# A change to a kernel

A Trainium2 kernel in Tile. Each change is traced through the code before it is run; then its result is given, and at the end why.

## The inputs

From the reference program:

~~~python
D_MODEL = 1024
BATCH = 1
SEQ = 512
DEPTH = 1
CHUNK = 64
D_MIX = D_MODEL
D_RNN = D_MIX // 2
RNN_BLOCKS = 8
RNN_BLOCK = D_RNN // RNN_BLOCKS
CONV_WIDTH = 4
RG_C = 8.0
N_HEADS = 8
HEAD_DIM = 64
D_ATTN = N_HEADS * HEAD_DIM
IDX_HEADS = 8
IDX_DIM = 64
TOPK_KEYS_MAX = 256
Q_BLOCK = 128
N_EXPERTS = 32
TOPK_EXPERTS = 4
D_FF = D_MODEL
SWIGLU_ALPHA = 1.702
SWIGLU_LIMIT = 7.0
MOE_BLOCK = 256
EPS = 1e-6
IN_SPLITS = [D_RNN, D_RNN, D_ATTN, D_ATTN, D_ATTN, IDX_HEADS * IDX_DIM, IDX_DIM, IDX_HEADS]
D_IN = sum(IN_SPLITS)
kernel_name = "hybrid_rglru_dsa_moe_adaln"
_drawn_inputs = setup_inputs
def setup_inputs(seed: int = 0) -> dict:
    key = jax.random.key(seed)
    ks = jax.random.split(key, 26)
    f32 = jnp.float32
    L = DEPTH
    def nrm(k, shape, scale):
        return jax.random.normal(k, shape, f32) * scale
    a_c = jax.random.uniform(ks[12], (L, D_RNN), f32, 0.81, 0.998)
    sig = a_c ** (1.0 / RG_C)
    return {
        "x": nrm(ks[0], (BATCH, SEQ, D_MODEL), 1.0),
        "c": nrm(ks[1], (BATCH, D_MODEL), 1.0),
        "w_ada": nrm(ks[2], (L, D_MODEL, 6 * D_MODEL), 0.5 * D_MODEL ** -0.5),
        "b_ada": nrm(ks[3], (L, 6 * D_MODEL), 0.02),
        "norm1_g": 1.0 + nrm(ks[4], (L, D_MODEL), 0.02),
        "w_in": nrm(ks[5], (L, D_MODEL, D_IN), D_MODEL ** -0.5),
        "conv_w": nrm(ks[6], (L, CONV_WIDTH, D_RNN), CONV_WIDTH ** -0.5),
        "conv_b": nrm(ks[7], (L, D_RNN), 0.02),
        "w_rg_a": nrm(ks[8], (L, RNN_BLOCKS, RNN_BLOCK, RNN_BLOCK), RNN_BLOCK ** -0.5),
        "b_rg_a": nrm(ks[9], (L, D_RNN), 0.02),
        "w_rg_x": nrm(ks[10], (L, RNN_BLOCKS, RNN_BLOCK, RNN_BLOCK), RNN_BLOCK ** -0.5),
        "b_rg_x": nrm(ks[11], (L, D_RNN), 0.02),
        "lru_lambda": jnp.log(sig) - jnp.log1p(-sig),
        "q_norm_g": 1.0 + nrm(ks[13], (L, HEAD_DIM), 0.02),
        "k_norm_g": 1.0 + nrm(ks[14], (L, HEAD_DIM), 0.02),
        "kidx_norm_g": 1.0 + nrm(ks[15], (L, IDX_DIM), 0.02),
        "rg_out_g": 1.0 + nrm(ks[16], (L, D_RNN), 0.02),
        "attn_out_g": 1.0 + nrm(ks[17], (L, D_ATTN), 0.02),
        "w_out": nrm(ks[18], (L, D_MIX, D_MODEL), D_MIX ** -0.5),
        "norm2_g": 1.0 + nrm(ks[19], (L, D_MODEL), 0.02),
        "w_router": nrm(ks[20], (L, D_MODEL, N_EXPERTS), D_MODEL ** -0.5),
        "b_router": nrm(ks[21], (L, N_EXPERTS), 0.01),
        "w1": nrm(ks[22], (L, N_EXPERTS, D_MODEL, 2 * D_FF), D_MODEL ** -0.5),
        "b1": nrm(ks[23], (L, N_EXPERTS, 2 * D_FF), 0.02),
        "w2": nrm(ks[24], (L, N_EXPERTS, D_FF, D_MODEL), D_FF ** -0.5),
        "b2": nrm(ks[25], (L, N_EXPERTS, D_MODEL), 0.02),
    }
def setup_inputs(seed=0):
    import zlib
    import numpy as np
    out = dict(_drawn_inputs(seed))
    spreads = {}
    factors = {'norm1_g': 3.487,
     'conv_b': 3.69,
     'b_rg_a': 8.0,
     'b_rg_x': 8.0,
     'q_norm_g': 8.0,
     'k_norm_g': 8.0,
     'kidx_norm_g': 4.812,
     'rg_out_g': 8.0,
     'attn_out_g': 8.0,
     'norm2_g': 3.954,
     'b_router': 7.618,
     'b1': 8.0,
     'b2': 43.744}
    for name, (base, spread) in spreads.items():
        noise = np.random.default_rng([zlib.crc32(name.encode()), seed]).standard_normal(out[name].shape)
        drawn = base * np.exp(spread * noise) if base else spread * noise
        out[name] = __import__('jax').numpy.asarray(drawn.astype(out[name].dtype))
    for name, factor in factors.items():
        out[name] = (out[name] * factor).astype(out[name].dtype)
    return out
~~~

## The kernel

This version passes the check below.

~~~python
from contextlib import ExitStack
import concourse.bass as bass
import concourse.tile as tile
from concourse import mybir
from concourse._compat import with_exitstack
F32 = mybir.dt.float32
F32R = mybir.dt.float32r
BF = mybir.dt.bfloat16
I32 = mybir.dt.int32
AF = mybir.ActivationFunctionType
OP = mybir.AluOpType
AX = mybir.AxisListType
PSUM = bass.MemoryType.PSUM
DRAM = bass.MemoryType.DRAM
S, D, H, HD, E, FF = 512, 1024, 8, 64, 32, 1024
NT = S // 128
KD = D // 128
EPS = 1e-6
NEG = -1.0e30
GONE = -3.0e38
LIMIT = 7.0
GLU_MAX = 6.9999532
CAP = 128
ARENA = 191
SLOT = 16
MAGIC = float(0x5F1FFFF9)
def at(ap, off, dims):
    return bass.AP(tensor=ap.tensor, offset=ap.offset + off, ap=dims)
@with_exitstack
def layer(ctx, tc, x, c, w_ada, b_ada, norm1_g, w_in, conv_w, conv_b, w_rg_a, b_rg_a, w_rg_x, b_rg_x,
          lru_lambda, q_norm_g, k_norm_g, kidx_norm_g, rg_out_g, attn_out_g, w_out, norm2_g,
          w_router, b_router, w1, b1, w2, b2, out, dbg=None):
    nc = tc.nc
    V, A, T, G = nc.vector, nc.scalar, nc.tensor, nc.gpsimd
    dbg = dbg or {}
    def dump(name, t):
        if name in dbg:
            nc.gpsimd.dma_start(dbg[name], t)
    const = ctx.enter_context(tc.tile_pool(name="const", bufs=1))
    dram = ctx.enter_context(tc.tile_pool(name="dram", bufs=1, space=DRAM))
    psp = ctx.enter_context(tc.tile_pool(name="psp", bufs=1, space=PSUM))
    base = (nc.sbuf_usable_end - ARENA * 1024) // 1024 * 1024
    views = {}
    h2_d = dram.tile([S, D], F32, name="h2_d")
    mod_d = dram.tile([4, D], F32, name="mod_d")
    out_rows = out[0]
    bk = [psp.tile([128, 512], F32, name=f"bank{i}") for i in range(8)]
    turn = {}
    def bank(*which):
        n = turn[which] = turn.get(which, -1) + 1
        return bk[which[n % len(which)]]
    def mem(kb, *shape, dt=F32):
        n = 1
        for d in shape:
            n *= d
        key = (kb, n, dt)
        if key not in views:
            assert kb * 1024 % 32 == 0 and kb * 1024 + n * (2 if dt == BF else 4) <= ARENA * 1024
            views[key] = nc.alloc_sbuf_tensor_at(f"mem{len(views)}", [128, n], dt, offset=base + int(kb * 1024)).ap()
        v = views[key]
        if len(shape) > 1:
            names = "abcd"[:len(shape)]
            v = v.rearrange(f"p ({' '.join(names)}) -> p {' '.join(names)}", **dict(zip(names, shape)))
        return v
    def pair(kb, blocks, n, per, src):
        step = per * n / 256
        raw = [mem(kb + step * j, per, n) for j in range(blocks // per)]
        for j, t in enumerate(raw):
            src(t, slice(j * per, j * per + per))
        return raw, [mem(kb + step * j, per, n, dt=F32R) for j in range(blocks // per)]
    R = [SLOT * i for i in range(7)]
    hh, hl = mem(R[5], KD, S, dt=F32R), mem(R[6], KD, S, dt=F32R)
    qiT = mem(R[3], H, S, dt=F32R)
    zq, zk = mem(R[3], NT, 512), mem(R[3] + 8, NT, 512)
    yR, yT = mem(R[4], 4, S), mem(R[4] + 8, 4, S)
    zv = mem(112, NT, 512)
    kiwi = mem(120, NT, HD + H)
    whi_at = (121.125, 131.375)
    wrt, cs32 = mem(139.375, KD, E), mem(140.375, KD, 32)
    xn = mem(141.625, NT, D)
    xr_gx = mem(141.625, 8, S + 3)
    xrp, gx = xr_gx[:, 0:4, :], xr_gx[:, 4:8, 0:S]
    kih, kil = mem(157.75, S, dt=F32R), mem(159.75, S, dt=F32R)
    kds = mem(161.75, S)
    rls = [mem(165.75 + 2 * j, S) for j in range(2)]
    masks = mem(169.75, 1280)
    mask = [masks[:, 64 * i * (i + 1):64 * (i + 1) * (i + 2)] for i in range(NT)]
    kh = mem(141.625, H, S, dt=F32R)
    kl = mem(161.75, 4, S, dt=F32R)
    qT = mem(174.75, H, S, dt=F32R)
    Ps = [mem(121.125 + 2 * j, S) for j in range(4)]
    PTs = [mem(129.125 + 2 * j, 4, 128) for j in range(4)]
    part = mem(R[6], NT, D)
    g1r, A2r, sh2r, h2 = [mem(R[0] + 4 * j, D) for j in range(4)]
    sqB = mem(137.125, 4, 128)
    x2T = mem(157.75, KD, 128)
    jp = mem(187, 128, dt=I32)
    G.iota(jp, pattern=[[1, 128]], base=0, channel_multiplier=-1)
    ident = const.tile([128, 128], F32)
    V.tensor_scalar(ident, jp, 0.0, None, op0=OP.is_equal)
    later = const.tile([128, 128], BF)
    V.tensor_scalar(later, jp, 0.0, None, op0=OP.is_gt)
    onesb = const.tile([128, 128], BF)
    V.memset(onesb, 1.0)
    ones = const.tile([128, 1], F32)
    V.memset(ones, 1.0)
    slots = const.tile([128, 128], BF)
    G.iota(slots, pattern=[[1, 128]], base=0, channel_multiplier=0, allow_small_or_imprecise_dtypes=True)
    pcol = const.tile([128, 1], F32)
    G.iota(pcol, pattern=[[0, 1]], base=0, channel_multiplier=1, allow_small_or_imprecise_dtypes=True)
    fold = const.tile([128, E], F32)
    V.tensor_add(fold, ident[:, 0:32], ident[:, 32:64])
    V.tensor_add(fold, fold, ident[:, 64:96])
    V.tensor_add(fold, fold, ident[:, 96:128])
    g2r = const.tile([128, D], F32)
    def rstd_of(ss, n, name, t=None):
        if t is None:
            t = const.tile([128, 3, ss.shape[-1]], F32, name=name)
        v, y, q = t[:, 0], t[:, 1], t[:, 2]
        V.tensor_scalar(v, ss, 1.0 / n, EPS, op0=OP.mult, op1=OP.add)
        yi = y.bitcast(I32)
        V.tensor_scalar(yi, v.bitcast(I32), 1, None, op0=OP.logical_shift_right)
        V.tensor_scalar(yi, yi, -1.0, MAGIC, op0=OP.mult, op1=OP.add)
        for a, b in ((0.703952253, 0.703952253 * 2.38924456), (0.5, 1.5), (0.5, 1.5)):
            V.scalar_tensor_tensor(q, y, -a, v, op0=OP.mult, op1=OP.mult)
            V.tensor_mul(q, q, y)
            V.scalar_tensor_tensor(y, q, b, y, op0=OP.add, op1=OP.mult)
        return y
    def hilo(hi, lo, src, sub=None):
        A.copy(hi, src)
        (sub or V).tensor_sub(lo, src, hi)
    def mm3(p, ah, al, bh, bl, k, n):
        T.matmul(p, ah, bh, start=(k == 0), stop=False)
        T.matmul(p, al, bh, start=False, stop=False)
        T.matmul(p, ah, bl, start=False, stop=(k == n - 1))
    nc.sync.dma_start(xn, x[0].rearrange("(i p) d -> p i d", p=128))
    cc = const.tile([128, KD], F32)
    nc.scalar.dma_start(cc, at(c, 0, [[KD, 128], [1, KD]]))
    bcols = const.tile([128, 3, KD], F32)
    nc.scalar.dma_start(bcols[:, 0, :], at(b_ada, D, [[KD, 128], [1, KD]]))
    nc.scalar.dma_start(bcols[:, 1, :], at(b_ada, 0, [[KD, 128], [1, KD]]))
    nc.scalar.dma_start(bcols[:, 2, :], at(norm1_g, 0, [[KD, 128], [1, KD]]))
    wa_v = w_ada[0].rearrange("(p k) n -> p k n", k=KD)
    wi_v = w_in[0].rearrange("(p k) n -> p k n", k=KD)
    ada = [mem(R[3 + j], 4, D) for j in range(4)]
    def load_ada(v, k, n):
        t = ada[2 * (1 - v) + k // 4]
        nc.sync.dma_start(t[:, k % 4:k % 4 + n], wa_v[:, k:k + n, v * D:(v + 1) * D])
    load_ada(1, 0, 4)
    load_ada(1, 4, 4)
    load_ada(0, 0, 4)
    sv = mem(188, 128)[0:43]
    r0 = 0
    for src, n in ((conv_w, 16), (conv_b, 4), (b_rg_a, 4), (b_rg_x, 4), (lru_lambda, 4), (rg_out_g, 4), (attn_out_g, 4)):
        nc.scalar.dma_start(sv[r0:r0 + n, :], at(src, 0, [[128, n], [1, 128]]))
        r0 += n
    for src in (q_norm_g, k_norm_g, kidx_norm_g):
        nc.scalar.dma_start(sv[r0:r0 + 1, :], at(src, 0, [[0, 1], [0, 2], [1, 64]]))
        r0 += 1
    def load_vki(t, ks):
        nc.sync.dma_start(t[:, :, 0:256], wi_v[:, ks, 2304:2560])
        nc.sync.dma_start(t[:, :, 256:328], wi_v[:, ks, 3072:3144])
    def load_in(kb, c0, n=512):
        return pair(kb, KD, n, 2, lambda t, ks: nc.sync.dma_start(t, wi_v[:, ks, c0:c0 + n]))
    def part_of(t, a, b):
        return [v[:, :, a:b] for v in t[0]], [v[:, :, a:b] for v in t[1]]
    ss = const.tile([128, NT], F32)
    for i in range(NT):
        A.activation(mem(R[0] + 4 * i, D), xn[:, i, :], AF.Square, accum_out=ss[:, i:i + 1])
    w_vki = pair(R[2], KD, 328, 2, load_vki)
    for k in range(4, 8):
        load_ada(0, k, 1)
    w_qi = load_in(R[0], 2560)
    w_xr = load_in(R[1], 0)
    cs = const.tile([128, KD], F32)
    A.activation(cs, cc, AF.Tanh, scale=0.5)
    V.scalar_tensor_tensor(cs, cs, 1.0, cc, op0=OP.add, op1=OP.mult)
    V.tensor_scalar(cs32, cs[:, :, None].to_broadcast([128, KD, 32]), 0.5, None, op0=OP.mult)
    svt = const.tile([128, 43], F32)
    p0 = bank(7)
    T.transpose(p0[:, :43], sv, ident[:43, :43])
    V.tensor_copy(svt, p0[:, :43])
    V.tensor_scalar(svt[:, 20:28], svt[:, 20:28], 0.5, None, op0=OP.mult)
    cw = lambda j, b: svt[:, j * 4 + b:j * 4 + b + 1]
    cb = lambda b: svt[:, 16 + b:17 + b]
    bra = lambda b: svt[:, 20 + b:21 + b]
    brx = lambda b: svt[:, 24 + b:25 + b]
    grg = lambda b: svt[:, 32 + b:33 + b]
    gat = lambda b: svt[:, 36 + b:37 + b]
    gq, gk, gki = svt[:, 40:41], svt[:, 41:42], svt[:, 42:43]
    coef = const.tile([128, 4], F32)
    A.activation(coef, svt[:, 28:32], AF.Exp, scale=-1.0)
    A.activation(coef, coef, AF.Ln, bias=1.0)
    V.tensor_scalar(coef, coef, -4.0, None, op0=OP.mult)
    rs1 = rstd_of(ss, D, "rs1")
    for i in range(NT):
        V.tensor_scalar(xn[:, i, :], xn[:, i, :], rs1[:, i:i + 1], None, op0=OP.mult)
    pa = bank(6)
    for k in range(KD):
        for g in range(4):
            t = ada[2 * (g // 2) + k // 4][:, k % 4, :].rearrange("q (p j) -> q j p", j=KD)
            T.matmul(pa[32 * g:32 * g + 32, :], cs32[:, k, :], t[:, 4 * (g % 2):4 * (g % 2) + 4, :],
                     start=(k == 0), stop=(k == KD - 1))
    ada1 = mem(184.75, 512)
    V.tensor_copy(ada1, pa)
    pt = bank(7).rearrange("p (j m) -> p j m", j=4)
    for j in range(4):
        T.transpose(pt[:, j, :], ada1[:, j * 128:(j + 1) * 128], ident)
    A1 = const.tile([128, KD], F32)
    B1 = const.tile([128, KD], F32)
    for o, b, m in ((A1, 0, 0), (B1, 1, 64)):
        V.tensor_add(o.rearrange("p (g j) -> p g j", g=2), pt[:, :, m:m + 64:32].rearrange("p j g -> p g j"),
                     bcols[:, b, :].rearrange("p (g j) -> p g j", g=2))
    V.scalar_tensor_tensor(A1, A1, 1.0, bcols[:, 2, :], op0=OP.add, op1=OP.mult)
    for k in range(KD):
        p = bank(2, 3)
        for i in range(NT):
            T.transpose(p[:, i * 128:(i + 1) * 128], xn[:, i, k::KD], ident)
        h = mem(176.75 + 2 * (k % 4), S)
        V.tensor_scalar(h, p, A1[:, k:k + 1], B1[:, k:k + 1], op0=OP.mult, op1=OP.add)
        A.activation(hh[:, k, :], p, AF.Identity, scale=A1[:, k:k + 1], bias=B1[:, k:k + 1])
        (G if k % 2 else V).tensor_sub(hl[:, k, :], h, hh[:, k, :])
    npiece = [0]
    def split_in(raw, low, sub=None):
        npiece[0] += 1
        hi = mem(whi_at[(npiece[0] + 1) % 2], KD, raw[0].shape[2], dt=F32R)
        for q in range(4):
            hilo(hi[:, 2 * q:2 * q + 2], low[q], raw[q], sub)
        return hi, lambda k: low[k // 2][:, k % 2]
    def tok_piece(t, evac, sub=None):
        n = t[0][0].shape[2]
        hi, lo = split_in(*t, sub)
        for i in range(NT):
            p = bank(0, 1)
            sl = slice(i * 128, (i + 1) * 128)
            for k in range(KD):
                mm3(p[:, :n], hh[:, k, sl], hl[:, k, sl], hi[:, k, :], lo(k), k, KD)
            evac(i, p)
    def ch_piece(t, evac, b0, sub=None):
        hi, lo = split_in(*t, sub)
        for b in range(2):
            p = bank(0, 1)
            sl = slice(b * 128, (b + 1) * 128)
            for k in range(KD):
                mm3(p, hi[:, k, sl], lo(k)[:, sl], hh[:, k, :], hl[:, k, :], k, KD)
            evac(b0 + b, p)
    def halves(piece, t, evac, sub=None):
        for a in range(2):
            piece(part_of(t, 256 * a, 256 * a + 256), *evac(a), sub)
    def ev_vki(i, p):
        A.copy(zv[:, i, 256:512], p[:, 0:256])
        A.copy(kiwi[:, i, :], p[:, 256:328])
    def ev_tok(z, c0):
        return lambda i, p: A.copy(z[:, i, c0:c0 + 256], p[:, :256])
    def ev_qi(b, p):
        a, o = 2 * b, 2 * b + 1
        A.copy(qiT[0:64, a, :], p[0:64])
        V.tensor_sub(qiT[64:128, a, :], p[0:64], qiT[0:64, a, :])
        A.copy(qiT[64:128, o, :], p[64:128])
        V.tensor_sub(qiT[0:64, o, :], p[64:128], qiT[64:128, o, :])
    def ev_xr(b, p):
        A.copy(xrp[:, b, 3:], p)
    def ev_xg(b, p):
        A.activation(gx[:, b, :], p, AF.Gelu_apprx_tanh)
    hi, lo = split_in(*w_vki)
    ps = [bk[j] for j in (0, 1, 4, 5)]
    for k in range(KD):
        for i in range(NT):
            sl = slice(i * 128, (i + 1) * 128)
            mm3(ps[i][:, :328], hh[:, k, sl], hl[:, k, sl], hi[:, k, :], lo(k), k, KD)
    for i in range(NT):
        ev_vki(i, ps[i])
    halves(ch_piece, w_qi, lambda a: (ev_qi, 2 * a))
    ssk = const.tile([128, NT], F32)
    for i in range(NT):
        A.activation(rls[0][:, 0:HD], kiwi[:, i, 0:HD], AF.Square, accum_out=ssk[:, i:i + 1])
    rki = rstd_of(ssk, HD, "rki")
    p = bank(4, 5)
    for i in range(NT):
        kd = kds.rearrange("p (i a d) -> p i a d", i=NT, a=2)[:, i]
        V.tensor_scalar(kd, kiwi[:, i, None, 0:HD].to_broadcast([128, 2, HD]), rki[:, i:i + 1], None, op0=OP.mult)
        T.transpose(p[:, i * 128:(i + 1) * 128], kd.rearrange("p a b -> p (a b)"), ident)
    A.activation(kih, p, AF.Copy, scale=gki)
    V.scalar_tensor_tensor(kil, p, gki, kih, op0=OP.mult, op1=OP.subtract)
    wis = const.tile([128, NT, H], F32)
    V.tensor_scalar(wis, kiwi[:, :, HD:], float(8 ** -0.5), None, op0=OP.mult)
    rl_n = [0]
    def scores(i):
        n = 128 * (i + 1)
        sc = mask[i]
        for h in range(H):
            p = bank(2, 3)
            q = qiT[:, h, i * 128:(i + 1) * 128]
            T.matmul(p[:, :n], q, kih[:, :n], start=True, stop=False)
            T.matmul(p[:, :n], q, kil[:, :n], start=False, stop=True)
            rl_n[0] += 1
            rl = rls[rl_n[0] % 2]
            A.activation(rl[:, :n], p[:, :n], AF.Relu, scale=float(HD ** -0.5))
            if h == 0:
                V.tensor_scalar(sc[:, :n], rl[:, :n], wis[:, i, 0:1], None, op0=OP.mult)
            else:
                V.scalar_tensor_tensor(sc[:, :n], rl[:, :n], wis[:, i, h:h + 1], sc[:, :n], op0=OP.mult, op1=OP.add)
        V.memset(sc[0:64, n - 64:n], NEG)
    m8s = [[const.tile([128, 8], F32, name=f"m8{i}{j}") for j in range(2)] for i in range(NT)]
    def select(i, r):
        sc, m8 = mask[i], m8s[i][r % 2]
        V.max(m8, sc)
        V.match_replace(sc, m8, sc, GONE)
        if r == 15:
            V.tensor_scalar(sc, sc, 0.5 * GONE, NEG, op0=OP.is_gt, op1=OP.mult)
    V.memset(mask[0], 0.0)
    V.memset(mask[0][0:64, 64:128], NEG)
    bd = mem(R[4] + 8, 2, 4, 128)
    def load_bd():
        G.memset(bd, 0.0)
        for g, w in enumerate((w_rg_a, w_rg_x)):
            for s in range(2):
                nc.scalar.dma_start(bd[s * 64:(s + 1) * 64, g, :, s * 64:(s + 1) * 64],
                                    w[0, s::2].rearrange("b i j -> i b j"))
    def rg_in(b):
        o = 174.75 + 8 * (b % 2)
        u, m, a2, ti = [mem(o + 2 * j, S) for j in range(4)]
        a = xrp[:, b, 3:]
        A.activation(u, xrp[:, b, 0:S], AF.Identity, scale=cw(0, b), bias=cb(b))
        for j in range(1, 4):
            V.scalar_tensor_tensor(u, xrp[:, b, j:j + S], cw(j, b), u, op0=OP.mult, op1=OP.add)
        for g, bias, t in ((0, bra(b), m), (1, brx(b), ti)):
            p = bank(4, 5)
            T.matmul(p, bd[:, g, b, :], u, start=True, stop=True)
            A.activation(t, p, AF.Tanh, scale=0.5, bias=bias)
        A.activation(a, m, AF.Exp, scale=coef[:, b:b + 1], bias=coef[:, b:b + 1])
        A.activation(m, m, AF.Tanh, scale=coef[:, b:b + 1], bias=coef[:, b:b + 1])
        A.activation(a2, a, AF.Square)
        V.scalar_tensor_tensor(m, a2, 1.0, m, op0=OP.add, op1=OP.mult)
        V.scalar_tensor_tensor(u, ti, 1.0, u, op0=OP.add, op1=OP.mult)
    def rg_out(b):
        o = 174.75 + 8 * (b % 2)
        u, m = mem(o, S), mem(o + 2, S)
        G.tensor_mul(u, u, m)
        V.tensor_tensor_scan(yR[:, b, :], xrp[:, b, 3:], u, 0.0, OP.mult, OP.add)
    def rg(b0):
        for b in (b0, b0 + 1):
            rg_in(b)
        for b in (b0, b0 + 1):
            m = mem(174.75 + 8 * (b % 2) + 2, S)
            A.activation(m, m, AF.Sqrt, scale=-0.25)
        for b in (b0, b0 + 1):
            rg_out(b)
    for i in range(1, NT):
        scores(i)
    nld = [0]
    def modulate(st):
        va, vb = ((2, 4), (3, 5))[st]
        brow, rowf, n2row = [mem(R[4] + 2 * j, 512) for j in range(3)]
        for u, v in enumerate((va, vb)):
            nc.sync.dma_start(brow[64 * u:64 * u + 64, :], at(b_ada, v * D, [[512, 2], [0, 32], [1, 512]]))
        if st == 0:
            nc.sync.dma_start(n2row[64:128, :], at(norm2_g, 0, [[512, 2], [0, 32], [1, 512]]))
        p = bank(7)
        for k in range(KD):
            for g in range(4):
                v = (va, vb)[g // 2]
                nld[0] += 1
                t = mem((161.75, 163.75, 129.125)[nld[0] % 3], 512)
                nc.sync.dma_start(t, wa_v[:, k, v * D + 512 * (g % 2):v * D + 512 * (g % 2) + 512])
                T.matmul(p[32 * g:32 * g + 32, :], cs32[:, k, :], t, start=(k == 0), stop=(k == KD - 1))
        V.tensor_add(rowf, p, brow)
        if st == 0:
            V.scalar_tensor_tensor(rowf[64:128, :], rowf[64:128, :], 1.0, n2row[64:128, :], op0=OP.add, op1=OP.mult)
        nc.sync.dma_start(mod_d[2 * st:2 * st + 2, :].rearrange("v (h n) -> (v h) n", h=2), rowf[0:128:32, :])
    modulate(0)
    for r in range(16):
        select(1, r)
    G.memset(xrp[:, :, 0:3], 0.0)
    load_bd()
    w_xg = load_in(R[2], 512)
    halves(ch_piece, w_xr, lambda a: (ev_xr, 2 * a), G)
    w_k = load_in(R[0], 1536)
    modulate(1)
    rg(0)
    halves(ch_piece, w_xg, lambda a: (ev_xg, 2 * a), G)
    rg(2)
    brt = const.tile([128, E], F32)
    nc.scalar.dma_start(brt, at(b_router, 0, [[0, 128], [1, E]]))
    nc.scalar.dma_start(wrt, w_router[0].rearrange("(p k) e -> p k e", k=KD))
    b1h = const.tile([128, FF], F32R)
    b1f = mem(174.75, FF)
    for q in range(2):
        for s in range(2):
            nc.scalar.dma_start(b1f[64 * q + 32 * s:64 * q + 32 * s + 32], b1[0, :, q * FF:(q + 1) * FF])
    b1o = b1f.rearrange("p (f two) -> p f two", two=2)[:, :, 1]
    V.tensor_scalar(b1o, b1o, 1.0, None, op0=OP.add)
    A.copy(b1h, b1f)
    for q in range(2):
        s = slice(64 * q + 32, 64 * q + 64)
        V.tensor_sub(b1h[s], b1f[s], b1h[s])
    w_q = load_in(R[1], 1024)
    dump("gx", gx)
    dump("xr", xrp)
    for b in range(4):
        G.tensor_mul(yR[:, b, :], gx[:, b, :], yR[:, b, :])
    dump("yR", yR)
    def norm_heads(z, name, kb, tmp):
        sa = const.tile([128, NT * H], F32, name="sa" + name)
        for i in range(NT):
            sq = tmp[i % 2].rearrange("p (h d) -> p h d", h=H)
            A.activation(sq, z[:, i].rearrange("p (h d) -> p h d", h=H), AF.Square)
            V.reduce_sum(sa[:, i * H:(i + 1) * H], sq, axis=AX.X)
        return rstd_of(sa, HD, name, mem(kb, 3, NT * H)).rearrange("p (i h) -> p i h", i=NT)
    def prep_k(pr, r):
        k2 = mem(R[4] + 8 + 4 * (pr % 2), NT, 2, 2, HD)
        for i in range(NT):
            z = zk[:, i, pr * 128:(pr + 1) * 128].rearrange("p (h d) -> p h d", h=2)
            (G if i % 2 else V).tensor_mul(k2[:, i], z[:, :, None, :].to_broadcast([128, 2, 2, HD]),
                         r[:, i, 2 * pr:2 * pr + 2, None, None].to_broadcast([128, 2, 2, HD]))
        for s in range(2):
            a = slice(64 * s, 64 * s + 64)
            p = bank(4, 5)
            for i in range(NT):
                T.transpose(p[:, i * 128:(i + 1) * 128], k2[:, i, s].rearrange("p a d -> p (a d)"), ident)
            A.activation(kh[:, 2 * pr + s, :], p, AF.Copy, scale=gk)
            V.scalar_tensor_tensor(kl[a, pr, :], p[a], gk[a], kh[a, 2 * pr + s, :], op0=OP.mult, op1=OP.subtract)
    def prep_q(pr):
        p = bank(4, 5)
        for i in range(NT):
            T.transpose(p[:, i * 128:(i + 1) * 128], zq[:, i, pr * 128:(pr + 1) * 128], ident)
        for s in range(2):
            a, b = slice(64 * s, 64 * s + 64), slice(64 - 64 * s, 128 - 64 * s)
            h = 2 * pr + s
            A.activation(qT[a, h, :], p[a], AF.Copy, scale=gq[a])
            V.scalar_tensor_tensor(qT[b, h, :], p[a], gq[a], qT[a, h, :], op0=OP.mult, op1=OP.subtract)
    halves(tok_piece, w_k, lambda a: (ev_tok(zk, 256 * a),), G)
    rk = norm_heads(zk, "k", 157.75, rls)
    for pr in range(4):
        prep_k(pr, rk)
    w_v = load_in(R[2], 2048, 256)
    halves(tok_piece, w_q, lambda a: (ev_tok(zq, 256 * a),), G)
    rq = norm_heads(zq, "q", 159.25, [mem(174.75 + 2 * j, S) for j in range(2)])
    for i in range(NT):
        z = zq[:, i].rearrange("p (h d) -> p h d", h=H)
        (G if i % 2 else V).tensor_mul(z, z, rq[:, i, :, None].to_broadcast([128, H, HD]))
    for pr in range(4):
        prep_q(pr)
    tok_piece(w_v, ev_tok(zv, 0), G)
    wo_v = w_out[0].rearrange("(b p) n -> p b n", p=128)
    wo = [pair(R[a], 4, D, 1, lambda t, bs, a=a: nc.sync.dma_start(t, wo_v[:, 4 * a + bs.start:4 * a + bs.stop]))
          for a in range(2)]
    natt = [0]
    def attend(i):
        n = 128 * (i + 1)
        ts = slice(i * 128, (i + 1) * 128)
        po = bank(6)
        for h in range(H):
            pr, s = h // 2, h % 2
            a = slice(64 * s, 64 * s + 64)
            p = bank(2, 3)
            T.matmul(p[:, :n], qT[:, h, ts], kh[:, h, :n], start=True, stop=False)
            T.matmul(p[:, :n], qT[a, h, ts], kl[a, pr, :n], start=False, stop=True)
            natt[0] += 1
            P, PT = Ps[natt[0] % 4], PTs[natt[0] % 4]
            st = const.tile([128, 3], F32, name="st", tag="st", bufs=4)
            V.tensor_tensor_reduce(P[:, :n], p[:, :n], mask[i], -float(HD ** -0.5), 3.0e38,
                                   OP.add, OP.min, st[:, 0:1])
            A.activation(P[:, :n], P[:, :n], AF.Exp, scale=-1.0, bias=st[:, 0:1], accum_out=st[:, 1:2])
            V.reciprocal(st[:, 2:3], st[:, 1:2])
            (V if h % 2 else G).tensor_scalar(P[:, :n], P[:, :n], st[:, 2:3], None, op0=OP.mult)
            pp = bank(4, 5)
            for j in range(i + 1):
                T.transpose(pp[:, j * 128:(j + 1) * 128], P[:, j * 128:(j + 1) * 128], ident)
            A.copy(PT[:, 0:i + 1, :], pp[:, :n].rearrange("p (j q) -> p j q", j=i + 1))
            for j in range(i + 1):
                T.matmul(po[a, pr * 128:(pr + 1) * 128], zv[:, j, h * HD:(h + 1) * HD], PT[:, j, :],
                         start=(j == 0), stop=(j == i))
        A.copy(yT[:, :, ts], po.rearrange("p (r q) -> p r q", r=4))
    def split_out(a, kb, g):
        raw, low = wo[a]
        hi = mem(kb, 4, D, dt=F32R)
        for b in range(4):
            A.activation(hi[:, b], raw[b][:, 0], AF.Copy, scale=g(b))
            V.scalar_tensor_tensor(low[b][:, 0], raw[b][:, 0], g(b), hi[:, b], op0=OP.mult, op1=OP.subtract)
        return hi, [v[:, 0] for v in low]
    def token_sums(p, sq, i):
        for b in range(4):
            T.matmul(p, sq[:, b, i * 128:(i + 1) * 128], ones, start=(b == 0), stop=(b == 3))
    ssA = const.tile([128, NT], F32)
    mh, ml = mem(R[3], 4, S, dt=F32R), mem(R[3] + 8, 4, S, dt=F32R)
    def rg_half():
        p = bank(7)
        sq = mem(R[6], 4, S)
        for b in range(4):
            A.activation(sq[:, b], yR[:, b], AF.Square)
        for i in range(NT):
            token_sums(p[:, i:i + 1], sq, i)
        V.tensor_copy(ssA, p[:, 0:NT])
        r = rstd_of(ssA, 512, "rA")
        for b in range(4):
            hilo(mh[:, b], ml[:, b], yR[:, b])
        wh, wl = split_out(0, R[2], grg)
        return r, wh, wl
    def rg_out_tile(i, r, wh, wl):
        for n in range(2):
            p = bank(0, 1)
            ns = slice(n * 512, (n + 1) * 512)
            for b in range(4):
                sl = slice(i * 128, (i + 1) * 128)
                mm3(p, mh[:, b, sl], ml[:, b, sl], wh[:, b, ns], wl[b][:, ns], b, 4)
            A.activation(part[:, i, ns], p, AF.Copy, scale=r[:, i:i + 1])
    def rows_of(st):
        for t, v in (((g1r, 0), (A2r, 1)), ((sh2r, 2), (g2r, 3)))[st]:
            nc.sync.dma_start(t, at(mod_d, v * D, [[0, 128], [1, D]]))
    def with_x(i):
        xt = mem(R[3] + 4 * (i % 2), D)
        nc.sync.dma_start(xt, x[0, i * 128:(i + 1) * 128, :])
        G.tensor_mul(part[:, i], part[:, i], g1r)
        G.tensor_add(part[:, i], part[:, i], xt)
    selb = const.tile([128, NT, E], BF)
    gts = const.tile([128, NT, E], F32)
    c0 = const.tile([128, E], F32)
    def router_weights():
        cols = const.tile([128, 2, KD], F32, name="cols2")
        for j in range(2):
            nc.sync.dma_start(cols[:, j, :], at(mod_d, (1 + j) * D, [[KD, 128], [1, KD]]))
        p = bank(7)
        for k in range(KD):
            T.matmul(p[:, :E], cols[:, 1, k:k + 1].to_broadcast([128, 128]), wrt[:, k, :], start=(k == 0), stop=(k == KD - 1))
        V.tensor_add(c0, p[:, :E], brt)
        V.tensor_mul(wrt, wrt, cols[:, 0, :, None].to_broadcast([128, KD, E]))
    def attn_out_tile(i, wh, wl):
        y = yT[:, :, i * 128:(i + 1) * 128]
        A.activation(sqB, y, AF.Square)
        p = bank(7)
        token_sums(p[:, 0:1], sqB, 0)
        r = rstd_of(p[:, 0:1], 512, f"rB{i}")
        bh, bl = [mem(R[4] + 4 * (i % 2) + 2 * j, 4, 128, dt=F32R) for j in range(2)]
        hilo(bh, bl, y)
        o = part[:, i]
        for n in range(2):
            p = bank(0, 1)
            ns = slice(n * 512, (n + 1) * 512)
            for b in range(4):
                mm3(p, bh[:, b], bl[:, b], wh[:, b, ns], wl[b][:, ns], b, 4)
            V.scalar_tensor_tensor(p, p, r, g1r[:, ns], op0=OP.mult, op1=OP.mult)
            V.tensor_add(o[:, ns], o[:, ns], p)
        for q in range(2):
            p = bank(4, 5)
            for k in range(4):
                T.transpose(p[:, k * 128:(k + 1) * 128], o[:, 4 * q + k::KD], ident)
            A.copy(x2T[:, 4 * q:4 * q + 4, :], p.rearrange("p (k t) -> p k t", k=4))
        ss2 = const.tile([128, 1], F32, name=f"ss2_{i}")
        A.activation(h2, o, AF.Square, accum_out=ss2)
        p = bank(7)
        for k in range(KD):
            T.matmul(p[:, :E], x2T[:, k, :], wrt[:, k, :], start=(k == 0), stop=(k == KD - 1))
        r = rstd_of(ss2, D, f"r2{i}")
        lg = const.tile([128, E], F32, name="lgr", tag="lgr", bufs=2)
        V.scalar_tensor_tensor(lg, p[:, :E], r, c0, op0=OP.mult, op1=OP.add)
        if "logits" in dbg:
            nc.gpsimd.dma_start(dbg["logits"][i * 128:(i + 1) * 128, :], lg)
        m8 = const.tile([128, 8], F32, name="m8r", tag="m8r", bufs=2)
        V.max(m8, lg)
        st = const.tile([128, 8], F32, name="str", tag="str", bufs=2)
        V.tensor_scalar(st[:, 0:1], m8[:, 0:1], -1.0, None, op0=OP.mult)
        A.activation(st[:, 4:8], m8[:, 0:4], AF.Exp, bias=st[:, 0:1], accum_out=st[:, 1:2])
        V.memset(m8[:, 4:8], 3.0e38)
        mr = const.tile([128, E], F32, name="mr", tag="mr", bufs=2)
        V.match_replace(mr, m8, lg, GONE)
        V.tensor_scalar(selb[:, i, :], mr, 0.5 * GONE, None, op0=OP.is_lt)
        V.reciprocal(st[:, 2:3], st[:, 1:2])
        A.activation(lg, lg, AF.Exp, bias=st[:, 0:1])
        V.scalar_tensor_tensor(gts[:, i, :], lg, st[:, 2:3], selb[:, i, :], op0=OP.mult, op1=OP.mult)
        V.scalar_tensor_tensor(h2, o, r, A2r, op0=OP.mult, op1=OP.mult)
        G.tensor_add(h2, h2, sh2r)
        nc.sync.dma_start(h2_d[i * 128:(i + 1) * 128, :], h2)
    for r in range(16):
        for i in (2, 3):
            select(i, r)
    attend(0)
    half_a = rg_half()
    attend(1)
    router_weights()
    for i in range(NT):
        rg_out_tile(i, *half_a)
    rows_of(0)
    rows_of(1)
    half_b = split_out(1, R[5], gat)
    for i in range(NT):
        with_x(i)
    attend(2)
    attn_out_tile(0, *half_b)
    attn_out_tile(1, *half_b)
    attend(3)
    attn_out_tile(2, *half_b)
    attn_out_tile(3, *half_b)
    dump("yT", yT)
    pos = const.tile([128, NT, E], F32)
    pay = const.tile([128, NT, E, 5], BF)
    for i in range(NT):
        G.memset(pay[:, i, :, 0], float(i))
        G.tensor_copy(pay[:, i, :, 1], pcol.to_broadcast([128, E]))
    pp = bank(2, 3)
    for i in range(NT):
        for j in range(i):
            T.matmul(pp[:, i * E:(i + 1) * E], onesb, selb[:, j, :], start=(j == 0), stop=False)
        T.matmul(pp[:, i * E:(i + 1) * E], later, selb[:, i, :], start=(i == 0), stop=True)
    for j in range(NT):
        T.matmul(pp[:, NT * E:NT * E + E], onesb, selb[:, j, :], start=(j == 0), stop=(j == NT - 1))
    cnt = const.tile([128, E], F32)
    V.tensor_copy(cnt, pp[:, NT * E:NT * E + E])
    un = mem(142, NT, E)
    ps_ = mem(142.5, NT, E)
    V.tensor_copy(ps_, pp[:, :NT * E].rearrange("p (i e) -> p i e", i=NT))
    for i in range(NT):
        V.tensor_scalar(un[:, i, :], cnt, pcol, float(128 * i), op0=OP.add, op1=OP.add)
    V.tensor_sub(un, un, ps_)
    V.tensor_sub(ps_, ps_, un)
    V.tensor_mul(ps_, ps_, selb)
    V.tensor_add(pos, ps_, un)
    rem = mem(143, NT, E)
    V.tensor_copy(pay[:, :, :, 2], gts)
    V.tensor_sub(rem, gts, pay[:, :, :, 2])
    V.tensor_copy(pay[:, :, :, 3], rem)
    V.tensor_sub(rem, rem, pay[:, :, :, 3])
    V.tensor_copy(pay[:, :, :, 4], rem)
    dump("gts", gts)
    dump("pos", pos)
    idx_all = const.tile([128, E], I32)
    gate_all = const.tile([128, E], F32)
    xg = mem(112, D)
    ah, al = mem(116, KD, CAP, dt=F32R), mem(120, KD, CAP, dt=F32R)
    xhl = [(mem(124 + 8 * j, KD, CAP, dt=F32R), mem(128 + 8 * j, KD, CAP, dt=F32R)) for j in range(2)]
    act, lin = mem(140, FF), mem(144, FF)
    hib = [mem(148 + 8 * j, 2 * FF, dt=F32R) for j in range(4)]
    ys = [mem(183 + 4 * j, D) for j in range(2)]
    nhi = [0]
    nslot = [0]
    def hi_buf():
        nhi[0] += 1
        return hib[nhi[0] % 4]
    order = (2, 3, 1, 5, 4, 0, 6)
    def wslot(blocks, n, per, src):
        nslot[0] += 1
        return pair(R[order[(nslot[0] - 1) % 7]], blocks, n, per, lambda t, ks: nc.sync.dma_start(t, src(ks)))
    def route(e0, n, place=None, load=None):
        place = place or (lambda i, e: pos[:, i, e:e + 1])
        load = load or (lambda i, e: pay[:, i, e, :])
        p = bank(4, 5)
        for e in range(e0, e0 + n):
            oh = mem(181 + e % 2, NT, CAP, dt=BF)
            for i in range(NT):
                V.tensor_scalar(oh[:, i, :], slots, place(i, e), None, op0=OP.is_equal)
            for i in range(NT):
                T.matmul(p[:, (e - e0) * 8:(e - e0) * 8 + 5], oh[:, i, :], load(i, e),
                         start=(i == 0), stop=(i == NT - 1))
        v = const.tile([128, 8, 5], F32, name="rtv", tag="rtv", bufs=2)
        V.tensor_copy(v[:, :n], p[:, :8 * n].rearrange("p (n c) -> p n c", c=8)[:, :, 0:5])
        V.scalar_tensor_tensor(idx_all[:, e0:e0 + n], v[:, :n, 0], 128.0, v[:, :n, 1], op0=OP.mult, op1=OP.add)
        V.tensor_add(v[:, :n, 2], v[:, :n, 2], v[:, :n, 3])
        V.tensor_add(gate_all[:, e0:e0 + n], v[:, :n, 2], v[:, :n, 4])
    def gather(e):
        G.indirect_dma_start(out=xg, out_offset=None, in_=h2_d,
                             in_offset=bass.IndirectOffsetOnAxis(ap=idx_all[:, e:e + 1], axis=0))
    def turn_x(e):
        xh, xl = xhl[e % 2]
        for q in range(2):
            p = bank(4, 5).rearrange("p (k t) -> p k t", k=4)
            for k in range(4):
                T.transpose(p[:, k, :], xg[:, 4 * q + k::KD], ident)
            hilo(xh[:, 4 * q:4 * q + 4], xl[:, 4 * q:4 * q + 4], p)
    w1_v = w1[0].rearrange("e (p k) n -> e p k n", k=KD)
    w2_v = w2[0].rearrange("e (p k) n -> e p k n", k=KD)
    def pick(e, q, sel):
        V.tensor_add(sel, ident[:, 64 * q + e:64 * q + e + 1].to_broadcast([128, CAP]),
                     ident[:, 64 * q + 32 + e:64 * q + 33 + e].to_broadcast([128, CAP]))
    def up(e, pick=pick, src=lambda e: w1_v[e]):
        xh, xl = xhl[e % 2]
        pu = bk[0:4]
        for q in range(2):
            sel = mem(180 + 0.5 * q, CAP, dt=F32R)
            pick(e, q, sel)
            for n in range(2):
                T.matmul(pu[2 * q + n], sel, b1h[:, n * 512:(n + 1) * 512], start=True, stop=False)
        for q in range(4):
            raw, low = wslot(2, 2 * FF, 1, lambda ks: src(e)[:, 2 * q + ks.start:2 * q + ks.stop, :])
            for j in range(2):
                k = 2 * q + j
                hi, lo = hi_buf(), low[j][:, 0]
                A.copy(hi, raw[j][:, 0])
                if k in (2, 6):
                    G.tensor_sub(lo, raw[j][:, 0], hi)
                else:
                    V.tensor_sub(lo, raw[j][:, 0], hi)
                for n in range(4):
                    T.matmul(pu[n], xh[:, k, :], hi[:, n * 512:(n + 1) * 512], start=False, stop=False)
                for n in range(4):
                    T.matmul(pu[n], xl[:, k, :], hi[:, n * 512:(n + 1) * 512], start=False, stop=False)
                for n in range(4):
                    T.matmul(pu[n], xh[:, k, :], lo[:, n * 512:(n + 1) * 512], start=False, stop=(k == KD - 1))
        for n in range(4):
            u = pu[n].rearrange("p (f two) -> p f two", two=2)
            sl = slice(n * 256, (n + 1) * 256)
            A.activation(act[:, sl], u[:, :, 0], AF.Gelu_apprx_sigmoid)
            V.tensor_scalar(lin[:, sl], u[:, :, 1], LIMIT + 1.0, 1.0 - LIMIT, op0=OP.min, op1=OP.max)
        V.scalar_tensor_tensor(act, act, GLU_MAX, lin, op0=OP.min, op1=OP.mult)
    def turn_act(e):
        for q in range(2):
            p = bank(4, 5).rearrange("p (k t) -> p k t", k=4)
            for k in range(4):
                T.transpose(p[:, k, :], act[:, 4 * q + k::KD], ident)
            hilo(ah[:, 4 * q:4 * q + 4], al[:, 4 * q:4 * q + 4], p)
    def down(e, src=lambda e: w2_v[e]):
        py = bk[6:8]
        for q in range(2):
            raw, low = wslot(4, D, 2, lambda ks: src(e)[:, 4 * q + ks.start:4 * q + ks.stop, :])
            for j in range(2):
                r, lo = [v[j].rearrange("p m n -> p (m n)") for v in (raw, low)]
                hi = hi_buf()
                A.copy(hi, r)
                V.tensor_sub(lo, r, hi)
                for m in range(2):
                    k = 4 * q + 2 * j + m
                    sl = [slice(m * D + n * 512, m * D + (n + 1) * 512) for n in range(2)]
                    for n in range(2):
                        T.matmul(py[n], ah[:, k, :], hi[:, sl[n]], start=(k == 0), stop=False)
                    for n in range(2):
                        T.matmul(py[n], al[:, k, :], hi[:, sl[n]], start=False, stop=False)
                    for n in range(2):
                        T.matmul(py[n], ah[:, k, :], lo[:, sl[n]], start=False, stop=(k == KD - 1))
        y = ys[e % 2]
        for n in range(2):
            sl = slice(n * 512, (n + 1) * 512)
            A.activation(y[:, sl], py[n], AF.Copy, scale=gate_all[:, e:e + 1])
        G.tensor_mul(y, y, g2r)
        G.indirect_dma_start(out=out_rows, out_offset=bass.IndirectOffsetOnAxis(ap=idx_all[:, e:e + 1], axis=0),
                             in_=y, in_offset=None, compute_op=OP.add)
    route(0, 4)
    gather(0)
    turn_x(0)
    gather(1)
    b2t = mem(187, D)
    nc.scalar.dma_start(b2t[0:E], b2[0])
    for i in range(NT):
        p = bank(4, 5)
        T.transpose(p[:E, :128], gts[:, i, :], ident)
        gT = mem(144 + 0.5 * (i % 2), 128)[0:E]
        V.tensor_copy(gT, p[:E, :128])
        for n in range(2):
            q = bank(6, 7)
            T.matmul(q, gT, b2t[0:E, n * 512:(n + 1) * 512], start=True, stop=True)
            o = part[:, i, n * 512:(n + 1) * 512]
            tmp = mem(183 + 2 * n, 512)
            V.tensor_mul(tmp, q, g2r[:, n * 512:(n + 1) * 512])
            V.tensor_add(o, o, tmp)
        G.dma_start(out_rows[i * 128:(i + 1) * 128, :], part[:, i, :])
    for e in range(E):
        if e % 4 == 2 and e + 2 < E:
            route(e + 2, 4)
        up(e)
        if e + 1 < E:
            turn_x(e + 1)
        if e + 2 < E:
            gather(e + 2)
        if e:
            down(e - 1)
        turn_act(e)
    down(E - 1)
    nb = const.tile([128, E], F32)
    upto = const.tile([128, E], F32)
    wk = mem(112, E)
    ones_e = mem(112.25, E)
    V.memset(ones_e, 1.0)
    V.tensor_scalar(nb, cnt, float(CAP), None, op0=OP.is_gt)
    for j in range(2, S // CAP):
        V.tensor_scalar(wk, cnt, float(j * CAP), None, op0=OP.is_gt)
        V.tensor_add(nb, nb, wk)
    V.tensor_tensor_scan(upto, ones_e, nb, 0.0, OP.mult, OP.add)
    more = const.tile([128, 1], I32)
    V.tensor_copy(more, upto[:, E - 1:E])
    now = const.tile([128, 1], F32)
    V.memset(now, 0.0)
    half = const.tile([128, 2], F32)
    V.memset(half, 0.0)
    V.memset(half[0:64, 0:1], 1.0)
    V.memset(half[64:128, 1:2], 1.0)
    blocks = nc.values_load(more[0:1, 0:1], min_val=0, max_val=S * 4 // (CAP + 1))
    with tc.For_i(0, blocks, 1):
        col = const.tile([128, 4], F32)
        ei = const.tile([128, 1], I32)
        hot = mem(112.5, E)
        V.tensor_scalar(wk, upto, now, None, op0=OP.is_le)
        V.reduce_sum(col[:, 0:1], wk, axis=AX.X)
        V.tensor_mul(wk, wk, nb)
        V.reduce_sum(col[:, 1:2], wk, axis=AX.X)
        V.tensor_sub(col[:, 2:3], col[:, 1:2], now)
        V.tensor_scalar(col[:, 2:3], col[:, 2:3], -1.0, float(CAP), op0=OP.add, op1=OP.mult)
        V.tensor_scalar(now, now, 1.0, None, op0=OP.add)
        V.tensor_copy(ei, col[:, 0:1])
        V.tensor_scalar(hot, slots[:, 0:E], col[:, 0:1], None, op0=OP.is_equal)
        V.tensor_mul(wk, hot, fold)
        V.reduce_sum(col[:, 3:4], wk, axis=AX.X)
        posE = mem(113, NT)
        payE = mem(113.5, NT, 5, dt=BF)
        for i in range(NT):
            V.tensor_mul(wk, hot, pos[:, i, :])
            V.reduce_sum(posE[:, i:i + 1], wk, axis=AX.X)
            for m in range(5):
                V.tensor_mul(wk, hot, pay[:, i, :, m])
                V.reduce_sum(col[:, 1:2], wk, axis=AX.X)
                V.tensor_copy(payE[:, i, m:m + 1], col[:, 1:2])
        V.tensor_scalar(posE, posE, col[:, 2:3], None, op0=OP.add)
        ev = nc.values_load(ei[0:1, 0:1], engines=[mybir.EngineType.SP], min_val=0, max_val=E - 1)
        def pick_e(e, q, sel):
            V.tensor_scalar(col[:, 1:2], half[:, q:q + 1], col[:, 3:4], None, op0=OP.mult)
            V.tensor_copy(sel, col[:, 1:2].to_broadcast([128, CAP]))
        route(0, 1, lambda i, e: posE[:, i:i + 1], lambda i, e: payE[:, i, :])
        gather(0)
        turn_x(0)
        up(0, pick_e, lambda e: w1[0, bass.ds(ev, 1)].rearrange("e (p k) n -> p (e k) n", k=KD))
        turn_act(0)
        down(0, lambda e: w2[0, bass.ds(ev, 1)].rearrange("e (p k) n -> p (e k) n", k=KD))
_INS = ['x', 'c', 'w_ada', 'b_ada', 'norm1_g', 'w_in', 'conv_w', 'conv_b', 'w_rg_a', 'b_rg_a', 'w_rg_x', 'b_rg_x',
        'lru_lambda', 'q_norm_g', 'k_norm_g', 'kidx_norm_g', 'rg_out_g', 'attn_out_g', 'w_out', 'norm2_g',
        'w_router', 'b_router', 'w1', 'b1', 'w2', 'b2']
def kernel(**inputs):
    import numpy as np
    import concourse.bacc as bacc
    from concourse.bass_utils import run_bass_kernel_spmd
    nc = bacc.Bacc("TRN2", target_bir_lowering=False, num_devices=1)
    arrays, args = {}, []
    for name in _INS:
        a = np.ascontiguousarray(inputs[name])
        arrays[f"in_{name}_dram"] = a
        args.append(nc.dram_tensor(f"in_{name}_dram", a.shape, mybir.dt.from_np(a.dtype), kind="ExternalInput").ap())
    args.append(nc.dram_tensor("out_0_dram", (1, S, D), F32, kind="ExternalOutput").ap())
    with tile.TileContext(nc) as tc:
        layer(tc, *args)
    r = run_bass_kernel_spmd(nc, [arrays], core_ids=[0])
    return r.results[0]["out_0_dram"]
~~~

## The check

Each version is built for the chip and then run in the instruction-level simulator with its race detector on. The run must end, and the outputs must be finite and agree with the reference within bounds. A version can fail by a data race, a semaphore race, a deadlock, NaN or inf, wrong values, a read of memory that it has not written, or a refusal by the build. The simulator fills memory that was never written with NaN and refuses most reads of bytes that still belong to an earlier tile. Tile gives a tile its slot at its first write; tiles of one tag take their slots in the order in which the code first writes them, while other ready work may be reordered; a deadlock over slots is found when the kernel is built.

## Change 1, to the kernel above

~~~diff
--- before.py
+++ after.py
@@ -261,7 +261,7 @@
     def ev_xr(b, p):
         A.copy(xrp[:, b, 3:], p)
     def ev_xg(b, p):
-        A.activation(gx[:, b, :], p, AF.Gelu_apprx_tanh)
+        A.copy(gx[:, b, :], p)
     hi, lo = split_in(*w_vki)
     ps = [bk[j] for j in (0, 1, 4, 5)]
     for k in range(KD):
@@ -317,37 +317,29 @@
             for s in range(2):
                 nc.scalar.dma_start(bd[s * 64:(s + 1) * 64, g, :, s * 64:(s + 1) * 64],
                                     w[0, s::2].rearrange("b i j -> i b j"))
+    rg_u, rg_m = mem(174.75, 4, S), mem(182.75, 4, S)
     def rg_in(b):
-        o = 174.75 + 8 * (b % 2)
-        u, m, a2, ti = [mem(o + 2 * j, S) for j in range(4)]
-        a = xrp[:, b, 3:]
+        u, m, a = rg_u[:, b], rg_m[:, b], xrp[:, b, 3:]
         A.activation(u, xrp[:, b, 0:S], AF.Identity, scale=cw(0, b), bias=cb(b))
         for j in range(1, 4):
             V.scalar_tensor_tensor(u, xrp[:, b, j:j + S], cw(j, b), u, op0=OP.mult, op1=OP.add)
-        for g, bias, t in ((0, bra(b), m), (1, brx(b), ti)):
-            p = bank(4, 5)
-            T.matmul(p, bd[:, g, b, :], u, start=True, stop=True)
-            A.activation(t, p, AF.Tanh, scale=0.5, bias=bias)
+        pr, pi = bank(4, 5), bank(4, 5)
+        T.matmul(pr, bd[:, 0, b, :], u, start=True, stop=True)
+        T.matmul(pi, bd[:, 1, b, :], u, start=True, stop=True)
+        A.activation(m, pr, AF.Tanh, scale=0.5, bias=bra(b))
+        A.activation(pi, pi, AF.Tanh, scale=0.5, bias=brx(b))
+        V.scalar_tensor_tensor(u, pi, 1.0, u, op0=OP.add, op1=OP.mult)
         A.activation(a, m, AF.Exp, scale=coef[:, b:b + 1], bias=coef[:, b:b + 1])
         A.activation(m, m, AF.Tanh, scale=coef[:, b:b + 1], bias=coef[:, b:b + 1])
-        A.activation(a2, a, AF.Square)
-        V.scalar_tensor_tensor(m, a2, 1.0, m, op0=OP.add, op1=OP.mult)
-        V.scalar_tensor_tensor(u, ti, 1.0, u, op0=OP.add, op1=OP.mult)
-    def rg_out(b):
-        o = 174.75 + 8 * (b % 2)
-        u, m = mem(o, S), mem(o + 2, S)
-        G.tensor_mul(u, u, m)
-        V.tensor_tensor_scan(yR[:, b, :], xrp[:, b, 3:], u, 0.0, OP.mult, OP.add)
-    def rg(b0):
-        for b in (b0, b0 + 1):
-            rg_in(b)
-        for b in (b0, b0 + 1):
-            m = mem(174.75 + 8 * (b % 2) + 2, S)
-            A.activation(m, m, AF.Sqrt, scale=-0.25)
-        for b in (b0, b0 + 1):
-            rg_out(b)
-    for i in range(1, NT):
-        scores(i)
+        A.activation(pr, a, AF.Square)
+        V.scalar_tensor_tensor(m, pr, 1.0, m, op0=OP.add, op1=OP.mult)
+    def rg_out():
+        A.activation(rg_m, rg_m, AF.Sqrt, scale=-0.25)
+        A.activation(gx, gx, AF.Gelu_apprx_tanh)
+        for b in range(4):
+            G.tensor_mul(rg_u[:, b], rg_u[:, b], rg_m[:, b])
+            V.tensor_tensor_scan(yR[:, b], xrp[:, b, 3:], rg_u[:, b], 0.0, OP.mult, OP.add)
+            G.tensor_mul(yR[:, b], gx[:, b], yR[:, b])
     nld = [0]
     def modulate(st):
         va, vb = ((2, 4), (3, 5))[st]
@@ -377,9 +369,10 @@
     halves(ch_piece, w_xr, lambda a: (ev_xr, 2 * a), G)
     w_k = load_in(R[0], 1536)
     modulate(1)
-    rg(0)
+    for b in range(4):
+        rg_in(b)
     halves(ch_piece, w_xg, lambda a: (ev_xg, 2 * a), G)
-    rg(2)
+    rg_out()
     brt = const.tile([128, E], F32)
     nc.scalar.dma_start(brt, at(b_router, 0, [[0, 128], [1, E]]))
     nc.scalar.dma_start(wrt, w_router[0].rearrange("(p k) e -> p k e", k=KD))
@@ -397,8 +390,6 @@
     w_q = load_in(R[1], 1024)
     dump("gx", gx)
     dump("xr", xrp)
-    for b in range(4):
-        G.tensor_mul(yR[:, b, :], gx[:, b, :], yR[:, b, :])
     dump("yR", yR)
     def norm_heads(z, name, kb, tmp):
         sa = const.tile([128, NT * H], F32, name="sa" + name)
~~~

### Trace

1. The diff, hunk by hunk.
 - `ev_xg`: Gelu becomes `A.copy(gx[:, b, :], p)`; touches `gx` and banks 0/1.
 - New views `rg_u` (arena 174.75, 4×512 fp32) and `rg_m` (182.75, same shape) replace the per-`b % 2` buffers.
 - `rg_in`: gates come from `pr, pi` in banks 4/5; the tanh of `pi` and the square go to PSUM; `ti` and `a2` vanish.
 - `rg_out` becomes one call: Sqrt over all `rg_m`, Gelu over all `gx`, then per block a multiply, a scan and a gate multiply.
 - `rg(b0)` is removed, and the two lines below it in the same block, `for i in range(1, NT):` / `scores(i)`, are removed too.
 - Call site: four `rg_in(b)` before the `w_xg` halves, `rg_out()` after.
 - The late `yR` multiply loop is removed, its work now inside `rg_out`.

2. `ev_xg`. ScalarE reads PSUM and writes SBUF, which it may do. `gx[:, b, :]` holds the raw projection until `A.activation(gx, gx, AF.Gelu_apprx_tanh)`. `ch_piece` calls `evac(b0 + b, p)` with b0 = 0 then 2, so blocks 0..3 are all written before `rg_out()`. The Gelu is elementwise in place on the same view. Closed by the call order `halves(ch_piece, w_xg, ...)`, `rg_out()`.

3. Space for the views, in bytes. 4·512·4 = 8192 bytes each. `rg_u` runs 174.75 to 182.75 KiB, `rg_m` 182.75 to 190.75 KiB. The end is 195328 bytes against `ARENA * 1024` = 195584, so 256 bytes remain and the assertion in `mem` holds. Do live data sit there? `h` (176.75 to 184.75) and `ada1` (184.75 to 186.75) are last used in the norm-1 phase, `jp` (187) and `sv` (188) in set-up. `qT` and `b1f` at 174.75 are written later in program order, after `rg_out()`. In the W-halves between, the pieces use 121.125 and 131.375 (8 KiB each for 256 columns), up to 139.375. No live overlap.

4. `rg_in`, b = 0. `pr, pi = bank(4, 5), bank(4, 5)` makes two successive turns over two banks, so the two are always different banks, whatever the starting parity. Two matmuls each have `start=True, stop=True`, 512 fp32 columns, one bank. The tanh of `pi` writes fp32 PSUM, a 4-byte write that the Trainium skill's page on PSUM allows ScalarE. `V.scalar_tensor_tensor(u, pi, 1.0, u, ...)` has one PSUM tensor input and one SBUF input; the same page limits VectorE to one PSUM tensor input, and that is kept. `V.scalar_tensor_tensor(m, pr, 1.0, m, ...)` likewise.

5. Does the order of values survive? `u` feeds both matmuls before it is overwritten by the gate product; Tile tracks that read-then-write through the accesses. `a` overwrites `xrp[:, b, 3:]` only after the four convolution reads of `xrp[:, b, ...]`. `pr` is read by the first tanh, then reused for a². Then m = (a²+1)·tanh(...), as before. For b = 3 the same holds with `rg_u[:, 3]` and `rg_m[:, 3]`, ending at 190.75. Closed.

6. `rg_out`. Sqrt with scale −0.25 over all four blocks equals the old pairwise one. GpSimd multiplies take SBUF operands only. The scan writes `yR[:, b]` and the next multiply takes `gx[:, b]` by it, which is what the removed loop did. `yR` at 64 to 72 overlaps `modulate`'s rows at R[4], whose last use, in `modulate(1)`, precedes it in code order. `dump` is inert with an empty `dbg`. Closed.

7. The removed `scores` loop. Question: does another line call `scores`? `def scores(i)` remains, and its only call was `scores(i)` for i = 1, 2, 3 just above `nld = [0]`. No added line restores it, so the function is now dead code. It held the only writes of `mask[1]`, `mask[2]` and `mask[3]` before selection: `V.tensor_scalar(sc[:, :n], rl[:, :n], ...)`, the accumulations, and `V.memset(sc[0:64, n - 64:n], NEG)`.

8. Which bytes are these? `masks = mem(169.75, 1280)` covers 169.75 to 174.75. `mask[0]` is columns 0..127, or 169.75 to 170.25, still written by two `V.memset` lines. `mask[1]` is columns 128..383 (170.25 to 171.25), `mask[2]` 384..767 (171.25 to 172.75), `mask[3]` 768..1279 (172.75 to 174.75).

9. Could another view have written those bytes earlier? `xn` is 141.625 to 157.625, `xr_gx` ends near 157.72, `kih`/`kil` end at 161.75, `kds` at 163.75, `rls` at 169.75. `h` starts at 176.75. The R slots end at 112, `zv` at 120, `kiwi` at 121.125, and `w_vki`'s `hi` piece lies inside 121.125 to 141.625. `modulate` streams at 161.75, 163.75 and 129.125, ending by 165.75. `hib`, which reaches 148 to 180, is written only in the expert phase. So nothing has written 170.25 to 174.75.

10. First read. After `modulate(0)`, `for r in range(16): select(1, r)` runs. At r = 0, `sc = mask[1]` and `V.max(m8, sc)` reads 256 columns per partition of never-written SBUF. `V.match_replace(sc, m8, sc, GONE)` reads them again. Later `select(2, r)` and `select(3, r)` do the same for 384 and 512 columns. Schedule cannot help: no writer exists to be ordered ahead.

11. How would it show if the read were let through? The fill is NaN, so `m8` becomes NaN on the way. At r = 15 the threshold `is_gt` then multiply by NEG may turn the mask finite, leaving wrong keys selected and no causal exclusion, so wrong values would follow. Both lie behind the unwritten read.

12. Weighing. The recurrence rewrite closes on banks, operands and space. The dropped `scores` loop is certain on every schedule, and its first consequence is the `V.max` in `select(1, 0)` reading memory never written. NaN on the way is the second way to name it, wrong attention the third. The forecast is a failure by a read of unwritten memory.

Verdict before the run: it reads memory that it has not written, or goes out of bounds (chance of passing: 2 in 100).

### Result

The version read memory that it had not written, or went out of bounds.

~~~text
RuntimeError: Attempt to read data for sbuf tensor mem18_91 (id: 24) accessed memory that's uninitialized
~~~

## Trying a fix

Steps 7 to 10 found this. Counting `views` from zero, `mem18` in the message is the nineteenth view, `masks = mem(169.75, 1280)`, whose unwritten part `select(1, 0)` reads. The suffix `_91` and id 24 add nothing. The two removed `scores` lines must return before selection.

~~~diff
--- before.py
+++ after.py
@@ -341,4 +341,6 @@
             V.tensor_tensor_scan(yR[:, b], xrp[:, b, 3:], rg_u[:, b], 0.0, OP.mult, OP.add)
             G.tensor_mul(yR[:, b], gx[:, b], yR[:, b])
+    for i in range(1, NT):
+        scores(i)
     nld = [0]
     def modulate(st):
~~~

With `scores(1)` to `scores(3)` back before `select`, columns 128 to 1279 of `masks` are all written, causal entries included. The loop uses `rls`, ending at 169.75, and banks 2/3, so it meets neither `rg_u` nor `rg_m` at 174.75 to 190.75. The remaining risk is a fault in the rewritten recurrence that the first run hid; its operands, banks and values agree with the passing version, so a pass is likely. Chance of passing: 94 in 100.

The patched version passed the check.

The run confirms that the two restored lines close the read of unwritten memory and that no further fault shows with the whole change in place. The patched version was not run on a chip. The patch cures the fault, adds no ordering beyond what the scores need, and gives up nothing of the batched recurrence. That rewrite passed only together with the restored loop, so no hunk of it is proven alone.

## Why change 1 failed

The rule that decides the case is the check's own: a VectorE instruction, here `V.max`, may not read memory that was never written. Before the change, the loop over `scores(i)` protected these lines. It wrote all the columns of `mask[1]`, `mask[2]` and `mask[3]` ahead of the first `select`, which writes a mask only after reading it.

A chip would be harmed too (not run): selection would rank whatever bytes lay in SBUF, without the `NEG` exclusion, so attention would be wrong.

The trace in hindsight. The forecast before the first run was right. Step 7 decided it by asking whether any line still calls `scores`; steps 8 to 10 carried it to the first read. Recounted: `masks` spans 5120 bytes, 169.75 to 174.75 KiB; `rg_m` ends 195328 bytes into the arena, 256 below 195584; `xr_gx` ends at 157.71875. Step 11, on NaN passing the threshold, was a conditional guess that the runs leave untested. The recurrence rewrite stays in the patched version, which passed, so the conclusions of steps 2 to 6 agree with that run, for the simulator only.

To carry over. When a rewrite deletes a block of helpers, list the calls deleted with it and check that each buffer still read later, here `mask[1]` to `mask[3]`, keeps a writer that is actually called before the first read.
